# A change to a kernel

A Trainium2 kernel in raw Bass. Each change is traced through the code before it is run; then its result is given, and at the end why.

## The inputs

From the reference program:

~~~python
D_MODEL = 1024
BATCH = 1
SEQ = 256
DEPTH = 2
CONV_CH = D_MODEL // 4
CONV_WIDTH = 31
MOBA_HEADS = 4
MOBA_HEAD_DIM = D_MODEL // 16
MOBA_WIDTH = MOBA_HEADS * MOBA_HEAD_DIM
MOBA_BLOCK = 256
MOBA_TOPK = 3
MOBA_Q_CHUNK = 64
GLA_HEADS = 4
GLA_WIDTH = D_MODEL // 2
GLA_DV = GLA_WIDTH // GLA_HEADS
GLA_DK = GLA_DV // 2
GLA_GATE_RANK = 16
GLA_TAU = 16.0
GLA_CHUNK = 32
MIX_WIDTH = CONV_CH + MOBA_WIDTH + GLA_WIDTH
D_FF = 2816
FFN_CONV_WIDTH = 3
NORM_EPS = 1e-6
NEG_INF = -1e30
COL_A = 2 * CONV_CH
COL_B = 3 * MOBA_WIDTH
COL_C_Q = GLA_HEADS * GLA_DK
COL_C_K = GLA_HEADS * GLA_DK
COL_C_V = GLA_WIDTH
COL_C_G = GLA_GATE_RANK
COL_C_R = GLA_WIDTH
COL_C = COL_C_Q + COL_C_K + COL_C_V + COL_C_G + COL_C_R
IN_COLS = COL_A + COL_B + COL_C
CTX_LEN = 256
GRID_W = 64
HEAD_DIM = 64
N_HEADS = D_MODEL // HEAD_DIM
NA_HEADS = N_HEADS // 2
WA_HEADS = N_HEADS - NA_HEADS
WA_KV_HEADS = max(1, WA_HEADS // 4)
NA_KH = 8
NA_KW = 16
WA_WINDOW = 128
WA_BLOCK = 128
N_MOD = 9
def setup_inputs(seed=0):
    out = dict(first_inputs(seed))
    for name, value in second_inputs(seed + 1).items():
        if name != "x":
            out[name + "_2"] = value
    return out
def setup_inputs(seed=0):
    import zlib
    import numpy as np
    out = dict(_drawn_inputs(seed))
    spreads = {}
    factors = {'conv_b': 2.856,
     'conv_ln_b': 5.712,
     'ffn_conv_b': 2.914,
     'b_ada_2': 2.778,
     'norm_g_2': 8.0,
     'qk_norm_g_2': 8.0,
     'na_rpb_2': 8.0,
     'wa_sink_2': 8.0}
    for name, (base, spread) in spreads.items():
        noise = np.random.default_rng([zlib.crc32(name.encode()), seed]).standard_normal(out[name].shape)
        drawn = base * np.exp(spread * noise) if base else spread * noise
        out[name] = __import__('jax').numpy.asarray(drawn.astype(out[name].dtype))
    for name, factor in factors.items():
        out[name] = (out[name] * factor).astype(out[name].dtype)
    return out
~~~

## The kernel

This version passes the check below. Parts that the changes do not touch are left out, as marked.

~~~python
from contextlib import ExitStack
import numpy as np
import concourse.bass as bass
from concourse import mybir
F32 = mybir.dt.float32
F32R = mybir.dt.float32r
I32 = mybir.dt.int32
ALU = mybir.AluOpType
ACT = mybir.ActivationFunctionType
AX = mybir.AxisListType
P = 128
D = 1024
KT = D // P
SEQ = 256
CTX = 256
DEPTH = 2
# ... lines 17 to 23 left out
RING = 4
AHEAD = 3
UNIT = 1024
BURST = 2
ADA_RING = 2 * BURST
N_MOD = 9
MODS = N_MOD * KT
# ... lines 31 to 42 left out
for _l in range(DEPTH):
# ... lines 44 to 54 left out
    _col(f"b_ada{_l}", MODS)
# ... lines 56 to 61 left out
N_PAR = _n
# ... lines 63 to 67 left out
class Stage:
    def __init__(self, kind, n_units, at, l=0, N=SEQ, blk=0, which=0, m0=0, pairs=0, ffn=0, gate=None, n=0,
                 last=False):
        self.kind, self.n_units = kind, n_units
        self.l, self.N, self.blk, self.which = l, N, blk, which
        self.m0, self.pairs, self.ffn, self.gate = m0, pairs, ffn, gate
        self.n, self.last = n, last
        self.u = at["u"]
        self.tok = at["tok"]
        self.h = at["h"]
        self.rs = at["rs"]
        self.sq = at["sq"]
        self.nm = at["nm"]
        self.ia = at["ia"]
        self.hid = at["hid"]
        self.grp = at["grp"]
        self.sunk = at["sunk"]
        self.ada = at["ada"]
class Group:
    def __init__(self, i, tok, nk, q, k, v, scale=1.0, mask=None, sink=None, sinks=None, si=0, out=None, yi=0,
                 dst=None, ada=None):
        self.i, self.tok, self.nk, self.scale = i, tok, nk, scale
        self.q, self.k, self.v, self.mask = q, k, v, mask
        self.sink, self.sinks, self.si = sink, sinks, si
        self.out, self.yi, self.dst = out, yi, dst
        self.ada = ada
# ... lines 94 to 97 left out
def make_plan():
    c = dict(u=0, tok=0, h=0, rs=0, sq=0, nm=0, ia=0, hid=0, grp=0, sunk=0, ada=0)
    stages = []
    def add(kind, units=0, more=(), **kw):
        stages.append(Stage(kind, units, c, **kw))
        c["u"] += units
        for name, n in dict(more).items():
            c[name] += n
    def ffn(l, N, blk, which=0, gate=None):
# ... lines 107 to 113 stand in the diff
        n = 2 * BURST if blk == 1 or (l == 0 and which < 2) else 0
        add("norm", more=dict(tok=1, h=8, rs=1, sq=1, nm=1, ada=n), l=l, N=N, blk=blk, which=which, n=n)
# ... lines 116 to 122 stand in the diff
    add("final", more=dict(tok=1, rs=1, sq=1, ada=2 * BURST), l=0, N=SEQ, blk=1, n=2 * BURST)
    assert c["ada"] == MODS
    for l in range(DEPTH):
        last = l == DEPTH - 1
        n2 = SEQ if last else SEQ + CTX
        add("mods", l=l)
        norm(l, SEQ + CTX, 2, 0)
        ffn(l, SEQ + CTX, 2, 0, 0)
        norm(l, SEQ + CTX, 2, 1)
        add("in2", units=18, more=dict(tok=5, ia=4), l=l, last=last)
        n = 4 * 2 * 2 * (n2 // SEQ)
        add("att2", more=dict(tok=1 + 4 + 8 + n, rs=1, grp=n, sunk=n // 2, ada=0 if last else BURST * n), l=l, last=last)
        add("out", units=8, more=dict(tok=2), l=l, N=n2, blk=2, gate=1)
        norm(l, n2, 2, 2)
        ffn(l, n2, 2, 1, 2)
# ... lines 138 to 140 left out
def bcast_last(ap, n):
    return ap.unsqueeze(2).to_broadcast([ap.shape[0], ap.shape[1], n])
# ... lines 143 to 149 left out
def up_loop(eng, st, split, post):
    for j in range(4):
        split(st.u + j)
    def macro(k, more):
        for j in range(4):
            split(st.u + 4 * (1 + k) + j, more)
            post(j, st.tok + k, k + more)
    turns = (st.pairs - 1) // 2
# ... lines 158 to 164 left out
    for k in range(2 * turns, st.pairs - 1):
        macro(k, 0)
    for j in range(4):
        post(j, st.tok + st.pairs - 1, st.pairs - 1)
class Semaphores:
    def __init__(self, new):
# ... lines 171 to 177 left out
        self.ada_used = new("ada_used")
        self.evac = new("evac")
# ... lines 180 to 209 left out
        self.gate_min = new("gate_min")
# ... lines 211 to 219 left out
        self.attn_sb = new("attn_sb")
# ... lines 221 to 225 left out
        self.ln_out = new("ln_out")
        self.ln_act = new("ln_act")
        self.mix_y = new("mix_y")
# ... lines 229 to 234 left out
        self.ada_in = [new(f"ada_in{i}") for i in range(ADA_RING)]
def build_kernel(nc, xT, ctxT, wstream, adastream, par, const, imask, outT):
    with ExitStack() as ctx:
# ... lines 238 to 246 left out
        PAR = sb("PAR", [P, N_PAR])
        CON = sb("CON", [P, N_CONST])
        MASKI = sb("MASKI", [P, P], I32)
        MOD = sb("MOD", [P, DEPTH, MODS, 2])
# ... lines 251 to 264 left out
        base = (nc.sbuf_base + 31) // 32 * 32
# ... lines 266 to 278 left out
        Q = at("Q", 0, [P, 8, 512])
        KM = at("KM", 16 * K, [P, 5, 512])
# ... lines 281 to 292 left out
        HC = at("HC", 52 * K, [P, 2, HALO + SEQ])
# ... lines 294 to 309 left out
        def ps(tok):
            return psum[tok % 2]
        S = Semaphores(lambda name: ctx.enter_context(nc.semaphore(name)))
        raw_in, ada_in = S.raw_in, S.ada_in
# ... lines 314 to 316 left out
        def par1(name, i=0, rows=slice(0, P)):
            o = _par[name] + i
            return PAR[rows, o:o + 1]
        ident = con("ident", 128)
        N_LOADS = 5
        def gain_of(st, kt, half):
            if st.blk == 1:
                return par1(("mix_g", "ffn_g")[st.which] + str(st.l), kt)
            return GAIN[:, st.which, kt, half:half + 1]
        def shift_of(st, kt, half):
            return MOD[:, st.l, 3 * st.which * KT + kt, half:half + 1]
# ... lines 328 to 331 left out
        def groups1(st):
            out = []
            causal = con("causal", 512)
            for t in range(2):
                for qt in range(2):
                    out.append(Group(
                        i=st.grp + len(out), tok=st.tok + 1 + len(out), nk=SEQ, scale=0.125,
# ... lines 339 to 345 stand in the diff
            band = con("band", 512)
            bias = BT[:, :, :].rearrange("p (h e) c -> p h (e c)", e=6)
            for qt in range(2 if st.last else 4):
                for wa in range(2):
                    for t in range(4):
# ... lines 351 to 353 left out
                        g = Group(i=st.grp + n, tok=st.tok + 13 + n, yi=st.grp + n - 4 * DEPTH, nk=nk,
# ... lines 355 to 358 left out
                        if wa:
                            o = _par[f"sink{st.l}"] + 2 * t
                            g.sinks = PAR[:, o:o + 2]
                            g.sink = lambda h, o=o: PAR[:, o + h:o + h + 1]
                            g.si = st.sunk + sum(x.sink is not None for x in out)
# ... lines 364 to 368 left out
                        a = st.ada + BURST * n
                        g.ada = a if a < ADA_UNITS else None
# ... lines 371 to 376 left out
        def _(sp):
            sp.dma_start(X[:, :, 0:SEQ], xT).then_inc(S.loaded, 16)
            sp.dma_start(CON[:, :], const).then_inc(S.loaded, 16)
            sp.dma_start(PAR[:, :], par).then_inc(S.loaded, 16)
            sp.dma_start(X[:, :, SEQ:512], ctxT).then_inc(S.loaded, 16)
            sp.dma_start(MASKI[:, :], imask).then_inc(S.loaded, 16)
            def load(slot, unit, lo_needed):
                wait(sp, S.w_lo, lo_needed)
                sp.dma_start(W_raw[:, slot, :], wstream[bass.ds(unit * P, P), :]).then_inc(raw_in[slot], 16)
# ... lines 386 to 393 left out
            sp.wait_ge(S.evac, TOTAL["tok"])
# ... lines 395 to 397 left out
        def _(pool):
            for a in range(ADA_RING):
                pool.dma_start(A_raw[:, a, :], adastream[P * a:P * a + P, :]).then_inc(ada_in[a], 16)
            pool.memset(AT[:, :, :], 0.0).then_inc(S.at_zero, 1)
            with pool.Fori(1, ADA_UNITS // ADA_RING) as i:
                for j in range(ADA_RING):
                    pool.wait_ge(S.ada_used, i * ADA_RING + j - ADA_RING + 1)
                    pool.dma_start(A_raw[:, j, :], adastream[bass.ds(i * ADA_RING * P + j * P, P), :]).then_inc(ada_in[j], 16)
        @block.tensor
        def _(pe):
            def three(out, wl, wh, xl, xh, start, stop):
                pe.matmul(out, wl, xh, start=start, stop=False, skip_group_check=True)
                pe.matmul(out, wh, xl, start=False, stop=False, skip_group_check=True)
                return pe.matmul(out, wh, xh, start=False, stop=stop, skip_group_check=True)
            def open_token(tok):
                wait(pe, S.evac, tok - 1)
            def feat_unit(ub, m, tok, q, N, h_wait):
                slot = (ub) % RING
                pe.wait_ge(S.w_lo, ub + 1 + 4 * m)
                for t in range(2):
                    for k in range(4):
                        kt = 4 * (q % 2) + k
                        if h_wait is not None:
                            wait(pe, S.h_ready, h_wait(kt))
                        c = slice(256 * k + 128 * t, 256 * k + 128 * t + 128)
                        mm = three(ps(tok)[:, 2 * (q // 2) + t, 0:N], W_lo[:, slot, c], W_hi[:, slot, c],
                                   H_lo[:, kt, 0:N], H_hi[:, kt, 0:N], kt == 0, kt == KT - 1)
# ... lines 425 to 429 left out
            def token_macro(ub, tok, N, width):
                for q in range(2 * width):
                    slot = (ub + q) % RING
                    pe.wait_ge(S.w_lo, ub + q + 1)
                    for tt in range(N // P):
                        for k in range(4):
                            kt = 4 * (q % 2) + k
                            o = (q // 2) * 256
                            three_t(ps(tok)[:, tt, o:o + 256], kt, slice(P * tt, P * tt + P), slot,
# ... lines 439 to 441 left out
            def three_t(out, kt, tk, slot, w, start=None, stop=None):
                start = (kt == 0) if start is None else start
                stop = (kt == KT - 1) if stop is None else stop
                pe.matmul(out, H_lo[:, kt, tk], W_hi[:, slot, w], start=start, stop=False, skip_group_check=True)
                pe.matmul(out, H_hi[:, kt, tk], W_lo[:, slot, w], start=False, stop=False, skip_group_check=True)
                product.last = pe.matmul(out, H_hi[:, kt, tk], W_hi[:, slot, w], start=False, stop=stop,
# ... lines 448 to 460 stand in the diff
                    for i, b in enumerate(blocks):
                        mm = pe.matmul(ps(tok)[:, 0, width * c:width * c + width], b, rhs,
                                       start=(i == 0), stop=(i == len(blocks) - 1), skip_group_check=True)
                mm.then_inc(S.stats, 1)
            def spread(tok, st_rs, outs):
                pe.wait_ge(S.rstd, st_rs + 1)
                for out, src, rep in outs:
                    if rep == P:
                        mm = pe.transpose(out, src.to_broadcast([P, P]), ident)
                    for h in range(2 if rep == 64 else 0):
                        mm = pe.matmul(out[64 * h:64 * h + 64], src[:, h:h + 1].to_broadcast([P, 64]), ident,
                                       start=True, stop=True, skip_group_check=True)
                return mm
            def norm(st):
# ... lines 475 to 488 stand in the diff
                feat_macro(st.u, 0, tok, SEQ, hw)
                feat_macro(st.u + 4, 0, tok + 1, SEQ)
# ... lines 491 to 494 left out
                for kt in range(KT):
                    c = slice(P * kt, P * kt + P)
                    mm = three(ps(tok + 2)[:, 2, 0:SEQ], W_lo[:, ub % RING, c], W_hi[:, ub % RING, c],
                               H_lo[:, kt, 0:SEQ], H_hi[:, kt, 0:SEQ], kt == 0, kt == KT - 1)
# ... lines 499 to 503 left out
            def scores(g):
                open_token(g.tok)
                for h in range(2):
                    b = slice(64 * h, 64 * h + 64)
                    mm = pe.matmul(ps(g.tok)[:, h, 0:g.nk], g.q[b], g.k[b], start=True, stop=True,
                                   skip_group_check=True)
                mm.then_inc(S.scores, 1)
            def probs_t(g):
                pe.wait_ge(S.probs, g.i + 1)
                for h in range(2):
                    for kb in range(g.nk // P):
                        mm = pe.transpose(ps(g.tok)[:, 2 + h, P * kb:P * kb + P],
                                          PR[:, g.i % 2, h, P * kb:P * kb + P], ident)
# ... lines 517 to 524 stand in the diff
                        mm = pe.matmul(ps(g.tok)[64 * h:64 * h + 64, 0, 0:P], g.v(h, kb),
# ... lines 526 to 531 stand in the diff
                    probs_t(g)
                    if i + 1 < len(gs):
                        scores(gs[i + 1])
                    weighted(g)
            def att1(st):
                l, tok = st.l, st.tok
                open_token(tok)
                pe.wait_ge(S.evac, tok)
                for t in range(2):
                    o = _par[f"gate_w{l}"] + P * t
# ... lines 542 to 547 stand in the diff
                pe.wait_ge(S.gla_in, l + 1)
                for tt in range(2):
                    for t in range(2):
# ... lines 551 to 553 left out
                for tt in range(2):
                    for pair in range(2):
                        for par_ in range(2):
# ... lines 557 to 559 left out
                            mm = pe.matmul(ps(tok)[:, 1 + par_, c:c + P], KG[b, pair, tk], QG[b, pair, tk],
                                           start=True, stop=True, skip_group_check=True)
# ... lines 562 to 565 left out
                for c in range(NCH - 1):
                    r = slice(CHUNK * (c % 4), CHUNK * (c % 4) + CHUNK)
                    for h in range(4):
                        o = (c // 4) * 256 + (h // 2) * 128
                        mm = pe.matmul(ps(tok)[64 * (h % 2):64 * (h % 2) + 64, c % 4, o:o + P],
# ... lines 571 to 576 stand in the diff
                pe.wait_ge(S.state, 16 * (l + 1))
                for h in range(4):
                    b = slice(64 * (h % 2), 64 * (h % 2) + 64)
                    for tt in range(2):
                        o = (h // 2) * SEQ + tt * P
                        pe.matmul(ps(tok)[:, h % 2, o:o + P], VG[:, tt, P * h:P * h + P],
                                  AT[:, 4 * (h % 2) + 2 * tt + h // 2, :], start=True, stop=False,
                                  skip_group_check=True)
                        for c in range(4 * tt, 4 * tt + 4):
# ... lines 586 to 588 left out
                            mm = pe.matmul(ps(tok)[:, h % 2, o2:o2 + CHUNK], ST[b, c, h // 2, :],
                                           QG[b, h // 2, CHUNK * c:CHUNK * c + CHUNK], start=False,
                                           stop=(c == 4 * tt + 3), skip_group_check=True)
                mm.then_inc(S.gla_o, 1)
                tok += 1
                open_token(tok)
                pe.wait_ge(S.tap, 2 * TAPS * (l + 1))
                for t in range(2):
# ... lines 597 to 605 stand in the diff
                tok += 1
                open_token(tok)
# ... lines 608 to 613 stand in the diff
                mm.then_inc(S.rstd_b, 1)
                tok += 1
                open_token(tok)
# ... lines 617 to 622 stand in the diff
                mm.then_inc(S.rstd_b, 1)
            def out_proj(st):
                wait(pe, S.h_ready, st.h)
                pe.wait_ge(S.evac, st.tok)
                for m in range(2):
                    feat_macro(st.u + 4 * m, 0, st.tok + m, st.N)
            def up(st):
                hw = lambda kt: st.h - 8 + kt + 1
# ... lines 631 to 644 stand in the diff
                    with pe.Fori(0, rest // 2) as i:
                        for b in range(2):
                            macro(st.tok + 1 + b, st.u + 4 * (1 + b), 2 * i, st.tok + b + 2 * i)
# ... lines 648 to 651 left out
                for m in range(1 + 2 * (rest // 2), st.pairs):
                    macro(st.tok + m, st.u + 4 * m, 0, st.tok + m - 1)
            def down(st):
                for hf in range(2):
                    tok = st.tok + hf
                    open_token(tok)
                    for j in range(st.pairs):
                        u = st.u + hf * st.pairs + j
                        pe.wait_ge(S.w_lo, u + 1)
                        pe.wait_ge(S.hid_ready, st.hid - st.pairs + j + 1)
                        for k in range(2):
                            for t in range(4):
                                c = slice(512 * k + P * t, 512 * k + P * t + P)
                                x = slice((2 * j + k) * st.N, (2 * j + k + 1) * st.N)
                                mm = three(ps(tok)[:, t, 0:st.N], W_lo[:, u % RING, c], W_hi[:, u % RING, c],
                                           HID_lo[:, x], HID_hi[:, x], j + k == 0, j == st.pairs - 1 and k == 1)
                        mm.then_inc(S.units_done, 1)
            def in2(st):
# ... lines 670 to 678 left out
                for q in range(2):
                    u = st.u + 16 + q
                    pe.wait_ge(S.w_lo, u + 1)
                    for k in range(4):
                        kt = 4 * q + k
                        c = slice(256 * k, 256 * k + P)
                        three(ps(tok)[:, 0, :], W_lo[:, u % RING, c], W_hi[:, u % RING, c],
                              H_lo[:, kt, :], H_hi[:, kt, :], kt == 0, kt == KT - 1)
# ... lines 687 to 692 left out
            def att2(st):
# ... lines 694 to 699 left out
                pe.wait_ge(S.rstd, st.rs + 1)
# ... lines 701 to 732 left out
        def _(act):
# ... lines 734 to 742 left out
            def rstd0(rs, n):
                act.wait_ge(S.var, rs + 1)
                act.activation(L_[:, 0:n], V_[:, 0:n], ACT.Ln).then_inc(S.log_var, 1)
                act.wait_ge(S.log_var, rs + 1)
                act.activation(R0[:, 0:n], L_[:, 0:n], ACT.Exp, scale=-0.5).then_inc(S.rstd0, 1)
            def norm(st):
                N = st.N
                wait(act, S.evac, st.tok)
# ... lines 751 to 807 left out
            def att1(st):
# ... lines 809 to 826 left out
                act.wait_ge(S.evac, st.tok + 5)
                act.activation(SQA[:, 2:4, :], OM[:, :, :], ACT.Square).then_inc(S.squared, 1)
                rstd0(st.rs + 1, 8)
                act.wait_ge(S.evac, st.tok + 8)
                act.activation(SQA[:, 4:8, :], OG[:, :, :], ACT.Square).then_inc(S.squared, 1)
                rstd0(st.rs + 2, 8)
                act.wait_ge(S.ln_out, l + 1)
# ... lines 834 to 838 left out
                act.wait_ge(S.mix_y, 2 * l + 1)
                act.activation(H_hi[:, 2:4, 0:SEQ], Y[:, 2:4, :], ACT.Copy).then_inc(S.mix_hi, 1)
                act.wait_ge(S.mix_y, 2 * l + 2)
# ... lines 842 to 845 left out
            def up(st):
                N = st.N
                if st.blk == 1:
                    def post(j, t, m):
# ... lines 850 to 857 left out
                        if j == 1:
                            act.wait_ge(S.evac, st.tok + 1 + m)
                            act.activation(SG[:, 0:2 * SEQ], U[:, 0:2, :].rearrange("p a b -> p (a b)"), ACT.Silu)\
                               .then_inc(S.silued, 1)
                        if j == 2:
                            act.wait_ge(S.hid_f32, st.hid + m + 1)
                            act.activation(HID_hi[:, bass.ds(512 * m, 512)], HF[:, 0:512], ACT.Copy)\
                               .then_inc(S.hid_hi, 1)
                else:
                    def post(j, t, m):
# ... lines 868 to 871 left out
                        if j == 2:
                            act.wait_ge(S.evac, st.tok + 1 + m)
                            act.activation(HID_hi[:, bass.ds(2 * N * m, 2 * N)], HF[:, 0:2 * N], ACT.Copy)\
# ... lines 875 to 891 left out
            def att2(st):
                rstd0(st.rs, 2 * len(qk_cols(st)))
                groups(groups2(st))
            table = dict(norm=norm, final=norm, in1=in1, att1=att1, out=plain, down=plain, up=up, in2=in2, att2=att2)
            act.wait_ge(S.loaded, 16 * N_LOADS)
            c = _par["cond"]
            act.activation(SC[:, :, :].rearrange("p a b -> p (a b)"), PAR[:, c:c + 16], ACT.Silu)\
# ... lines 899 to 905 left out
        def _(dve):
# ... lines 907 to 918 left out
            def rstd(rs, src, n, size, eps):
                dve.wait_ge(S.stats, rs + 1)
                dve.tensor_scalar(V_[:, 0:n], src, 1.0 / size, eps, ALU.mult, ALU.add).then_inc(S.var, 1)
                dve.wait_ge(S.rstd0, rs + 1)
                step(dve.scalar_tensor_tensor(T_[:, 0:n], R0[:, 0:n], -0.5, R0[:, 0:n], ALU.mult, ALU.mult))
                step(dve.tensor_tensor(T_[:, 0:n], T_[:, 0:n], V_[:, 0:n], ALU.mult))
                dve.scalar_tensor_tensor(RS[:, 0:n], T_[:, 0:n], 1.5, R0[:, 0:n], ALU.add, ALU.mult)\
                   .then_inc(S.rstd, 1)
# ... lines 927 to 944 stand in the diff
                    dve.wait_ge(S.gain_ready, st.l + 1)
                rstd(st.rs, ps(tok)[:, 0, 0:N // P], N // P, D, EPS)
                dve.wait_ge(S.rstd_b, st.sq + 1)
                wait(dve, S.evac, st.tok)
                if st.kind == "final":
                    for kt in range(KT):
# ... lines 951 to 954 left out
                for kt in range(KT):
# ... lines 956 to 960 left out
                if not st.n:
                    release(S.scaled, 8 * st.nm + 8)
                for kt in range(KT):
                    dve.wait_ge(S.h_hi, 8 * st.nm + kt + 1)
                    for hf in halves(N):
                        c = slice(SEQ * hf, SEQ * hf + SEQ)
                        if st.blk == 1:
                            a = dve.tensor_tensor(H_lo[:, kt, c], TMP[:, kt, c], H_hi[:, kt, c].bitcast(F32),
                                                  ALU.subtract)
                        else:
                            a = dve.scalar_tensor_tensor(H_lo[:, kt, c], TMP[:, kt, c], shift_of(st, kt, hf),
                                                         H_hi[:, kt, c].bitcast(F32), ALU.add, ALU.subtract)
# ... lines 973 to 976 left out
            def maxima(g):
# ... lines 978 to 980 left out
                if g.mask is not None:
                    w = g.mask.shape[2]
                    step(dve.tensor_tensor(ps(g.tok)[:, 0:2, 0:w], ps(g.tok)[:, 0:2, 0:w], g.mask, ALU.add))
                if g.sink is None and g.scale == 1.0:
                    dve.tensor_reduce(NM[:, b, :], sc, AX.X, ALU.max, negate=True).then_inc(S.negmax, 1)
                else:
                    step(dve.tensor_reduce(NM[:, b, :], sc, AX.X, ALU.max, negate=True))
                    if g.sink is None:
# ... lines 989 to 992 left out
            def normalise(g):
                dve.wait_ge(S.probs_exp, g.i + 1)
                b = g.i % 2
                if g.sink is not None:
                    dve.wait_ge(S.sink_exp, g.si + 1)
                    step(dve.tensor_tensor(SM[:, b, :], SM[:, b, :], ES[:, b, :], ALU.add))
# ... lines 999 to 1002 left out
            def result(g):
                if g.out is None:
                    dve.wait_ge(S.pv, g.i + 1)
                    a = dve.tensor_copy(g.dst, ps(g.tok)[:, 0, 0:P])
                else:
# ... lines 1008 to 1014 stand in the diff
                maxima(gs[0])
                if extra:
# ... lines 1017 to 1026 left out
            def in1(st):
# ... lines 1028 to 1030 left out
                def tap():
# ... lines 1032 to 1036 left out
                    src = HC[:, t, k:k + SEQ]
                    if k == 0:
                        dve.tensor_scalar(AC[:, t, :], src, w, par1(f"conv_b{l}", t), ALU.mult, ALU.add)\
                           .then_inc(S.tap, 1)
                    else:
                        dve.wait_ge(S.tap, t0 + n - 1)
                        dve.scalar_tensor_tensor(AC[:, t, :], src, w, AC[:, t, :], ALU.mult, ALU.add)\
                           .then_inc(S.tap, 1)
                for j in range(st.n_units + 1):
                    if j < st.n_units:
                        split(u + j)
                    if j == 4:
# ... lines 1049 to 1051 left out
                        dve.tensor_tensor(HC[:, :, HALO:HALO + SEQ], ps(tok)[:, 0:2, 0:SEQ], SGM[:, :, :], ALU.mult)\
                           .then_inc(S.evac, 1)
                        dve.wait_ge(S.evac, tok + 1)
                    if j == 8:
                        done(u + 8)
                        dve.tensor_copy(Q[:, 0:2, 0:SEQ], ps(tok + 1)[:, 0:2, 0:SEQ])
                        dve.tensor_copy(KM[:, 0:2, 0:SEQ], ps(tok + 1)[:, 2:4, 0:SEQ]).then_inc(S.evac, 1)
                    if j == 11:
                        done(u + 11)
                        dve.tensor_copy(V[:, 0:2, 0:SEQ], ps(tok + 2)[:, 0:2, 0:SEQ])
                        dve.tensor_copy(GG[0:16, :], ps(tok + 2)[0:16, 2, 0:SEQ]).then_inc(S.evac, 1)
                    if j == 15:
                        done(u + 15)
                        dve.tensor_copy(QG[:, :, :], ps(tok + 3)[:, 0:2, 0:SEQ])
                        dve.tensor_copy(KG[:, :, :], ps(tok + 3)[:, 2:4, 0:SEQ]).then_inc(S.evac, 1)
                    if j == 19:
                        done(u + 19)
                        dve.tensor_copy(VG[:, :, :], ps(tok + 4)[:, 0:2, :]).then_inc(S.evac, 1)
# ... lines 1070 to 1074 left out
                release(S.in_act, st.ia + 1)
            def att1(st):
                l, tok = st.l, st.tok
                dve.wait_ge(S.evac, tok)
                dve.wait_ge(S.gate_abs, 2 * (l + 1))
                lg = ps(tok)[:, 0, :].rearrange("p (t n) -> p t n", t=2)
# ... lines 1081 to 1087 stand in the diff
                    for t in range(2):
                        a = dve.tensor_tensor_scan(GS[:, t, :], con("reset", 256), LA[:, t, :], 0.0, ALU.mult, ALU.add)
                    step(a)
# ... lines 1091 to 1105 left out
                dve.wait_ge(S.attnT, l + 1)
                dve.wait_ge(S.at_zero, 1)
                for par_ in range(2):
# ... lines 1109 to 1115 stand in the diff
                    dve.memset(ST[:, 0, pair, :], 0.0).then_inc(S.state, 1)
                for c in range(NCH - 1):
                    for pair in range(2):
                        ds = ps(tok)[:, c % 4, (c // 4) * 256 + pair * 128:(c // 4) * 256 + pair * 128 + P]
                        dve.wait_ge(S.state, 16 * l + 2 * c + pair + 1)
# ... lines 1121 to 1126 stand in the diff
                dve.tensor_copy(OG[:, 0:2, :], ps(tok)[:, 0, :].rearrange("p (t n) -> p t n", t=2))
                dve.tensor_copy(OG[:, 2:4, :], ps(tok)[:, 1, :].rearrange("p (t n) -> p t n", t=2))\
                   .then_inc(S.evac, 1)
# ... lines 1130 to 1133 left out
                rstd(st.rs, ps(tok)[:, 0, 0:2], 2, 2 * P, LN_EPS)
                dve.wait_ge(S.rstd_b, st.sq + 1)
                for t in range(2):
# ... lines 1137 to 1143 stand in the diff
                for t in range(2):
# ... lines 1145 to 1151 stand in the diff
                for i, h in enumerate((0, 2, 1, 3)):
# ... lines 1153 to 1159 stand in the diff
                a.then_inc(S.mix_y, 1)
                for i, (a_, b_, n) in enumerate(((0, 2, 2), (2, 4, 2), (4, 8, 4))):
                    dve.wait_ge(S.mix_hi, 3 * l + i + 1)
# ... lines 1163 to 1165 left out
            def update(st, tok, m, end):
                done(end)
                dve.wait_ge(S.evac, tok)
                if st.blk == 1:
                    dve.tensor_tensor(X[:, 4 * m:4 * m + 4, 0:SEQ], ps(tok)[:, :, 0:SEQ],
                                      X[:, 4 * m:4 * m + 4, 0:SEQ], ALU.add).then_inc(S.evac, 1)
                else:
                    for t in range(4):
                        for hf in halves(st.N):
                            c = slice(SEQ * hf, SEQ * hf + SEQ)
                            a = dve.scalar_tensor_tensor(X[:, 4 * m + t, c], ps(tok)[:, t, c],
                                                         GATE[:, st.gate, 4 * m + t, hf:hf + 1],
                                                         X[:, 4 * m + t, c], ALU.mult, ALU.add)
                    a.then_inc(S.evac, 1)
# ... lines 1180 to 1185 left out
            def down(st):
                n = st.pairs
# ... lines 1188 to 1192 left out
            def up(st):
                N = st.N
                if st.blk == 1:
                    def post(j, t, m):
                        if j == 0:
                            o = _par[f"ffn_conv{st.l}"]
                            for k in (1, 2):
                                for b in range(4):
                                    if k == 1:
                                        dve.wait_ge(S.biased, 4 * (st.hid) + 4 * m + b + 1)
                                    else:
                                        dve.wait_ge(S.conv1, 4 * (st.hid) + 4 * m + b + 1)
                                    c = o + 4 * b + 16 * m + 2 - k
                                    a = dve.scalar_tensor_tensor(U[:, b, k:SEQ], ps(t)[:, b, 0:SEQ - k],
# ... lines 1207 to 1214 stand in the diff
                                              ALU.mult).then_inc(S.hid_f32, 1)
                        if j == 3:
                            dve.wait_ge(S.hid_hi, st.hid + m + 1)
                            c = bass.ds(512 * m, 512)
                            dve.tensor_tensor(HID_lo[:, c], HF[:, 0:512], HID_hi.bitcast(F32)[:, c], ALU.subtract)\
                               .then_inc(S.hid_ready, 1)
                else:
                    def post(j, t, m):
                        if j == 1:
                            dve.wait_ge(S.silued, st.hid + m + 1)
                            wait(dve, S.hid_ready, st.hid + m)
                            dve.tensor_tensor(HF[:, 0:2 * N].rearrange("p (a b) -> p a b", a=2),
                                              SG[:, 0:2 * N].rearrange("p (a b) -> p a b", a=2),
                                              ps(t)[:, 2:4, 0:N], ALU.mult).then_inc(S.evac, 1)
                        if j == 3:
                            dve.wait_ge(S.hid_hi, st.hid + m + 1)
                            c = bass.ds(2 * N * m, 2 * N)
# ... lines 1232 to 1234 left out
            def mods(st):
                l = st.l
                dve.wait_ge(S.evac, st.tok)
                m9 = MOD[:, l, :, :].rearrange("p (j k) b -> p j k b", j=N_MOD)
                for w in range(3):
                    o = _par[f"norm_g{l}"] + 8 * w
                    g = bcast_last(PAR[:, o:o + 8], 2)
                    step(dve.tensor_scalar(GAIN[:, w, :, :], m9[:, 3 * w + 1, :, :], 1.0, None, ALU.add))
# ... lines 1243 to 1246 left out
            def in2(st):
                u, tok = st.u, st.tok
                nq = SEQ if st.last else 512
                for j in range(st.n_units + 1):
                    if j < st.n_units:
                        split(u + j)
                    if j in (4, 8, 12):
                        dve.wait_ge(S.in_act, st.ia + j // 4)
                        m = j // 4 - 1
                        dst = (Q[:, 0:4, 0:nq], Q[:, 4:8, 0:nq], KM[:, 0:4, :])[m]
                        dve.tensor_copy(dst, ps(tok + m)[:, :, 0:(nq if m < 2 else 512)]).then_inc(S.evac, 1)
                    if j == 16:
                        done(u + 16)
                        dve.tensor_copy(V[:, :, 0:512], ps(tok + 3)[:, :, :]).then_inc(S.evac, 1)
                    if j == 18:
                        dve.wait_ge(S.in_act, st.ia + 4)
                        dve.tensor_copy(KM[:, 4, :], ps(tok + 4)[:, 0, :])
                        dve.tensor_copy(V[:, :, 512:640], ps(tok + 4)[:, 1, :].rearrange("p (t n) -> p t n", t=4))\
                           .then_inc(S.evac, 1)
            def att2(st):
# ... lines 1267 to 1269 left out
                dve.wait_ge(S.evac, tok)
                rstd(st.rs, ps(tok)[:, 0, 0:n], n, 64, EPS)
                release(S.rstd, st.rs + 1)
                for b, (dst, gi, scale, w) in enumerate(((Q[:, 0:4, 0:nq], 0, 0.125, nq), (Q[:, 4:8, 0:nq], 2, 0.125, nq),
# ... lines 1274 to 1281 left out
                    dve.scalar_tensor_tensor(dst, dst, gcol, ps(tok + 1 + b)[:, 0:k, 0:w], ALU.mult, ALU.mult)\
                       .then_inc(S.evac, 1)
                    dve.wait_ge(S.evac, tok + 2 + b)
# ... lines 1285 to 1292 left out
                dve.tensor_tensor(KM[:, 4, 0:SEQ], KM[:, 4, 0:SEQ], ROT[:, 4, :], ALU.add).then_inc(S.roped, 1)
                tok += 5
                o = _par["c_colmask"]
                for b in range(8):
                    dve.wait_ge(S.bias_ps, 8 * l + b + 1)
                    src = ps(tok + b)[:, 0, 0:384].rearrange("p (c n) -> p n c", n=48)
                    dve.tensor_tensor(BT[:, :, 8 * b:8 * b + 8], src, bcast_mid(CON[:, o + 8 * b:o + 8 * b + 8], 48),
                                      ALU.add).then_inc(S.evac, 1)
                dve.wait_ge(S.evac, tok + 8)
# ... lines 1302 to 1353 left out
        for n, src in (("conv_b", "conv_b"), ("ln_g", "conv_ln_g"), ("ln_b", "conv_ln_b"), ("moba_g", "moba_out_g"),
                       ("gate_b", "gla_gate_b"), ("gla_g", "gla_out_g")):
# ... lines 1356 to 1383 left out
    for st in PLAN:
# ... lines 1385 to 1437 left out
~~~

## The check

Each version is built for the chip and then run in the instruction-level simulator with its race detector on. The run must end, and the outputs must be finite and agree with the reference within bounds. A version can fail by a data race, a semaphore race, a deadlock, NaN or inf, wrong values, a read of memory that it has not written, or a refusal by the build. The simulator fills memory that was never written with NaN and refuses most reads of bytes that still belong to an earlier tile.

## Change 1, to the kernel above

~~~diff
--- before.py
+++ after.py
@@ -107,7 +107,7 @@
         groups = [PAIRS] if N == SEQ else [6, 5]
         m0 = 0
         for g in groups:
-            add("up", units=4 * g, more=dict(tok=g, hid=g, ada=BURST * g if blk == 1 else 0), l=l, N=N, blk=blk, m0=m0, pairs=g, ffn=which)
+            add("up", units=4 * g, more=dict(tok=g, hid=g), l=l, N=N, blk=blk, m0=m0, pairs=g, ffn=which)
             add("down", units=2 * g, more=dict(tok=2), l=l, N=N, blk=blk, m0=m0, pairs=g, gate=gate, ffn=which)
             m0 += g
     def norm(l, N, blk, which):
@@ -116,7 +116,7 @@
     for l in range(DEPTH):
         norm(l, SEQ, 1, 0)
         add("in1", units=23, more=dict(tok=6, ia=1), l=l)
-        add("att1", more=dict(tok=11, h=8, rs=3, sq=3, grp=4, ada=2 * BURST), l=l)
+        add("att1", more=dict(tok=11, h=8, rs=3, sq=3, grp=4, ada=13 * BURST), l=l)
         add("out", units=8, more=dict(tok=2), l=l, N=SEQ, blk=1)
         norm(l, SEQ, 1, 1)
         ffn(l, SEQ, 1)
@@ -339,7 +339,7 @@
                         q=Q[:, t, P * qt:P * qt + P], k=KM[:, t, 0:SEQ],
                         v=lambda h, kb, t=t: V[:, kb, 64 * (2 * t + h):64 * (2 * t + h) + 64],
                         mask=bcast_mid(causal[:, SEQ * qt:SEQ * qt + SEQ], 2), dst=OM[:, t, P * qt:P * qt + P],
-                        ada=st.ada + BURST * len(out) if len(out) < 2 else None))
+                        ada=st.ada + BURST * (1 + len(out))))
             return out
         def groups2(st):
             out = []
@@ -448,13 +448,13 @@
                                          skip_group_check=True)
             def last_of_unit():
                 product.last.then_inc(S.units_done, 1)
-            def ada_burst(out, a, m=0, start=True):
-                for j in range(BURST):
+            def ada_burst(out, a, n=BURST):
+                for j in range(n):
                     slot = (a + j) % ADA_RING
-                    pe.wait_ge(ada_in[slot], 16 * (a // ADA_RING + 1) + 8 * m)
+                    pe.wait_ge(ada_in[slot], 16 * ((a + j) // ADA_RING + 1))
                     for kt in range(KT):
                         mm = pe.matmul(out[:, 2 * j:2 * j + 2], A_raw[:, slot, P * kt:P * kt + P], SC[:, kt, :],
-                                       start=start and kt == 0, stop=kt == KT - 1, skip_group_check=True)
+                                       start=(kt == 0), stop=(kt == KT - 1), skip_group_check=True)
                     mm.then_inc(S.ada_used, 1)
             def stats(tok, cols, rhs, width):
                 for c, blocks in enumerate(cols):
@@ -475,14 +475,16 @@
                 tok = st.tok
                 tts = st.N // P
                 open_token(tok)
+                if st.n:
+                    ada_burst(ps(tok)[:, 2, :], st.ada)
                 pe.wait_ge(S.squared, st.sq + 1)
                 stats(tok, [[SQ[:, kt, P * tt:P * tt + P] for kt in range(KT)] for tt in range(tts)],
                       con("ones", 1), 1)
+                if st.n:
+                    ada_burst(ps(tok)[:, 3, :], st.ada + BURST)
                 mm = spread(tok, st.rs, [(ps(tok)[:, 1, P * tt:P * tt + P], RS[:, tt:tt + 1], P)
                                          for tt in range(tts)])
                 mm.then_inc(S.rstd_b, 1)
-                for b in range(0, st.n, BURST):
-                    ada_burst(ps(tok)[:, 2, 2 * b:], st.ada + b)
             def in1(st):
                 tok = st.tok
                 hw = lambda kt: st.h - 8 + kt + 1
@@ -517,8 +519,6 @@
                 mm.then_inc(S.probsT, 1)
             def weighted(g):
                 pe.wait_ge(S.probsT_sb, g.i + 1)
-                if g.ada is not None:
-                    ada_burst(ps(g.tok)[:, 2, :], g.ada)
                 for h in range(2):
                     n = g.nk // P
                     for kb in range(n):
@@ -526,6 +526,8 @@
                                        PTS[:, g.i % 2, h, P * kb:P * kb + P], start=(kb == 0), stop=(kb == n - 1),
                                        skip_group_check=True)
                 mm.then_inc(S.pv, 1)
+                if g.ada is not None:
+                    ada_burst(ps(g.tok)[:, 2, :], g.ada)
             def groups(gs):
                 scores(gs[0])
                 for i, g in enumerate(gs):
@@ -542,6 +544,7 @@
                     mm = pe.matmul(ps(tok)[:, 0, SEQ * t:SEQ * t + SEQ], PAR[0:16, o:o + P], GG[0:16, :],
                                    start=True, stop=True, skip_group_check=True)
                 mm.then_inc(S.gate_logits, 1)
+                ada_burst(ps(tok)[:, 1, :], st.ada)
                 groups(groups1(st))
                 tok += 5
                 open_token(tok)
@@ -571,6 +574,7 @@
                                        KDT[r, c // 4, 64 * h:64 * h + 64], VG[r, c // 4, P * h:P * h + P],
                                        start=True, stop=True, skip_group_check=True)
                 mm.then_inc(S.d_state, 1)
+                ada_burst(ps(tok - 1)[:, 3, :], st.ada + 5 * BURST, 2 * BURST)
                 tok += 1
                 open_token(tok)
                 pe.wait_ge(S.attn_sb, l + 1)
@@ -597,9 +601,11 @@
                     mm = pe.matmul(ps(tok)[:, 2, 0:SEQ], con("mean256", 128), AC[:, t, :], start=(t == 0),
                                    stop=(t == 1), skip_group_check=True)
                 mm.then_inc(S.mu, 1)
+                ada_burst(ps(tok)[:, 3, :], st.ada + 7 * BURST)
                 pe.wait_ge(S.squared, st.sq + 1)
                 stats(tok, [[SQA[:, t, P * tt:P * tt + P] for t in range(2)] for tt in range(2)],
                       con("ones", 1), 1)
+                ada_burst(ps(tok)[:, 3, 2 * BURST:], st.ada + 8 * BURST)
                 mm = spread(tok, st.rs, [(ps(tok)[:, 1, P * tt:P * tt + P], RS[:, tt:tt + 1], P)
                                          for tt in range(2)])
                 mm.then_inc(S.rstd_b, 1)
@@ -608,6 +614,7 @@
                 pe.wait_ge(S.squared, st.sq + 2)
                 stats(tok, [[SQA[:, 2 + t, P * tt:P * tt + P]] for t in range(2) for tt in range(2)],
                       con("two", 2), 2)
+                ada_burst(ps(tok)[:, 3, :], st.ada + 9 * BURST, 2 * BURST)
                 mm = spread(tok, st.rs + 1, [(ps(tok)[:, 1, SEQ * t + P * tt:SEQ * t + P * tt + P],
                                               RS[:, 4 * t + 2 * tt:4 * t + 2 * tt + 2], 64)
                                              for t in range(2) for tt in range(2)])
@@ -617,6 +624,7 @@
                 pe.wait_ge(S.squared, st.sq + 3)
                 stats(tok, [[SQA[:, 4 + t, P * tt:P * tt + P]] for t in range(4) for tt in range(2)],
                       con("ones", 1), 1)
+                ada_burst(ps(tok)[:, 3, :], st.ada + 11 * BURST, 2 * BURST)
                 mm = spread(tok, st.rs + 2, [(ps(tok)[:, 1 + t // 2, SEQ * (t % 2) + P * tt:SEQ * (t % 2) + P * tt + P],
                                               RS[:, 2 * t + tt:2 * t + tt + 1], P)
                                              for t in range(4) for tt in range(2)])
@@ -631,14 +639,9 @@
                 def macro(m_tok, ub, m, evac_base):
                     wait(pe, S.evac, evac_base)
                     for q in range(4):
-                        burst(m_tok, q, m)
                         feat_unit(ub + q, m, m_tok, q, st.N, None)
-                def burst(tok, q, m):
-                    if q == 3 and st.blk == 1:
-                        ada_burst(ps(tok)[:, 3, SEQ:SEQ + 2 * BURST], st.ada + BURST * (tok - st.tok), m, start=False)
                 open_token(st.tok)
                 for q in range(4):
-                    burst(st.tok, q, 0)
                     feat_unit(st.u + q, 0, st.tok, q, st.N, hw if q < 2 else None)
                 rest = st.pairs - 1
                 if rest // 2 > 1:
@@ -927,18 +930,17 @@
             def release(sem, value):
                 dve.wait_ge(sem, value)
                 dve.sem_inc(S.evac, 1)
-            def modulation(src, a, m=0):
+            def modulation(src, a, n=BURST):
+                dve.wait_ge(S.ada_used, a + n)
                 l, t = divmod(a, MODS)
+                assert t + n <= MODS
                 o = _par[f"b_ada{l}"] + t
-                dst = MOD[:, l, bass.ds(t + BURST * m, BURST), :]
-                return dve.tensor_tensor(dst, src.rearrange("p (a b) -> p a b", b=2),
-                                         bcast_last(PAR[:, bass.ds(o + BURST * m, BURST)], 2), ALU.add)
+                return dve.tensor_tensor(MOD[:, l, t:t + n, :], src[:, 0:2 * n].rearrange("p (a b) -> p a b", b=2),
+                                         bcast_last(PAR[:, o:o + n], 2), ALU.add)
             def bursts(st):
-                for b in range(0, st.n, BURST):
-                    dve.wait_ge(S.ada_used, st.ada + st.n)
-                    a = modulation(ps(st.tok)[:, 2, 2 * b:2 * b + 2 * BURST], st.ada + b)
                 if st.n:
-                    a.then_inc(S.evac, 1)
+                    modulation(ps(st.tok)[:, 2, :], st.ada)
+                    modulation(ps(st.tok)[:, 3, :], st.ada + BURST).then_inc(S.evac, 1)
             def norm(st):
                 N, tok = st.N, st.tok
                 if st.blk == 2:
@@ -1008,7 +1010,7 @@
                     dve.wait_ge(S.y_hi, g.yi + 1)
                     a = dve.tensor_tensor(H_lo[g.out], ps(g.tok)[:, 0, 0:P], H_hi[g.out].bitcast(F32), ALU.subtract)
                 if g.ada is not None:
-                    a = modulation(ps(g.tok)[:, 2, 0:2 * BURST], g.ada)
+                    a = modulation(ps(g.tok)[:, 2, :], g.ada)
                 a.then_inc(S.evac, 1)
             def groups(gs, extra=()):
                 extra = list(extra)
@@ -1081,7 +1083,7 @@
                 for t in range(2):
                     b = par1(f"gate_b{l}", t)
                     dve.tensor_scalar(LA[:, t, :], lg[:, t, :], b, 0.0, ALU.add, ALU.min).then_inc(S.gate_min, 1)
-                release(S.gate_min, 2 * (l + 1))
+                modulation(ps(tok)[:, 1, :], st.ada).then_inc(S.evac, 1)
                 def cumulate():
                     dve.wait_ge(S.gate_l, l + 1)
                     step(dve.tensor_tensor(LA[:, :, :], LA[:, :, :], EN[:, :, :], ALU.subtract))
@@ -1109,7 +1111,6 @@
                     a = dve.copy_predicated(AT[:, 4 * par_:4 * par_ + 4, :], bcast_mid(MASKI[:, :], 4),
                                             ps(tok)[:, 1 + par_, :].rearrange("p (t n) -> p t n", t=4))
                 a.then_inc(S.attn_sb, 1)
-                release(S.attn_sb, l + 1)
                 tok += 1
                 dve.wait_ge(S.d_state, l + 1)
                 for pair in range(2):
@@ -1121,6 +1122,7 @@
                         e = CHUNK * c + CHUNK - 1
                         dve.scalar_tensor_tensor(ST[:, c + 1, pair, :], ST[:, c, pair, :], EG[:, pair, e:e + 1], ds,
                                                  ALU.mult, ALU.add).then_inc(S.state, 1)
+                modulation(ps(tok - 1)[:, 3, :], st.ada + 5 * BURST, 2 * BURST).then_inc(S.evac, 1)
                 release(S.state, 16 * (l + 1))
                 tok += 1
                 dve.wait_ge(S.gla_o, l + 1)
@@ -1137,7 +1139,7 @@
                     a = dve.scalar_tensor_tensor(TMPA[:, t, :], AC[:, t, :], par1(f"ln_g{l}", t),
                                                  ps(tok)[:, 1, 0:SEQ], ALU.mult, ALU.mult)
                 a.then_inc(S.ln_out, 1)
-                release(S.ln_out, l + 1)
+                modulation(ps(tok)[:, 3, :], st.ada + 7 * BURST, 2 * BURST).then_inc(S.evac, 1)
                 tok += 1
                 rstd(st.rs + 1, ps(tok)[:, 0, 0:8], 8, 64, EPS)
                 dve.wait_ge(S.rstd_b, st.sq + 2)
@@ -1145,7 +1147,7 @@
                     a = dve.scalar_tensor_tensor(Y[:, 2 + t, :], OM[:, t, :], par1(f"moba_g{l}", t),
                                                  ps(tok)[:, 1, SEQ * t:SEQ * t + SEQ], ALU.mult, ALU.mult)
                 a.then_inc(S.mix_y, 1)
-                release(S.mix_y, 2 * l + 1)
+                modulation(ps(tok)[:, 3, :], st.ada + 9 * BURST, 2 * BURST).then_inc(S.evac, 1)
                 tok += 1
                 rstd(st.rs + 2, ps(tok)[:, 0, 0:8], 8, P, EPS)
                 dve.wait_ge(S.rstd_b, st.sq + 3)
@@ -1153,7 +1155,7 @@
                     a = dve.scalar_tensor_tensor(OG[:, i, :], OG[:, i, :], par1(f"gla_g{l}", h),
                                                  ps(tok)[:, 1 + i // 2, SEQ * (i % 2):SEQ * (i % 2) + SEQ],
                                                  ALU.mult, ALU.mult)
-                a.then_inc(S.evac, 1)
+                modulation(ps(tok)[:, 3, :], st.ada + 11 * BURST, 2 * BURST).then_inc(S.evac, 1)
                 dve.wait_ge(S.evac, tok + 1)
                 for i, h in enumerate((0, 2, 1, 3)):
                     a = dve.tensor_tensor(Y[:, 4 + h, :], OG[:, i, :], SR[:, h, :], ALU.mult)
@@ -1207,8 +1209,7 @@
                                                                  PAR[:, bass.ds(c, 1)], U[:, b, k:SEQ], ALU.mult, ALU.add)
                                     if k == 1:
                                         a.then_inc(S.conv1, 1)
-                            base = st.ada + BURST * (t - st.tok)
-                            modulation(ps(t)[:, 3, SEQ:SEQ + 2 * BURST], base, m - (t - st.tok)).then_inc(S.evac, 1)
+                            a.then_inc(S.evac, 1)
                         if j == 2:
                             dve.wait_ge(S.silued, st.hid + m + 1)
                             dve.tensor_tensor(HF[:, 0:512], SG[:, 0:512], U[:, 2:4, :].rearrange("p a b -> p (a b)"),
~~~

### Trace

1. The hunks, in order.
- `up` loses its `ada` count; `att1` goes from `2 * BURST` to `13 * BURST`.
- `groups1`: all four groups get `ada=st.ada + BURST*(1+len(out))`.
- `ada_burst(out, a, n)`: per-unit slot wait, no `m`, always `start=(kt == 0)`.
- `norm` on PE: bursts into bank 2 before the stats and bank 3 before the spread.
- `weighted`: the burst into bank 2 follows the PV products.
- `att1` on PE: bursts into bank 1 (token 0), bank 3 of `ps(tok - 1)` after `d_state`, and bank 3 of the last three tokens.
- `up` on PE: bursts removed.
- `modulation(src, a, n)` waits `S.ada_used` itself; `bursts` reads banks 2 and 3.
- `att1` on DVE: `release` of `gate_min`, `attn_sb`, `ln_out` and `mix_y` removed; modulations carry `S.evac` instead, one of them just before `release(S.state, ...)`.
- `up` on DVE: `evac` sits on the last convolution step.

2. Counts. Block 1 has two norms per layer at 4 units, so 16 over two layers; `att1` gives 2 * 26 = 52; `final` gives 4. The total is 72, and `MODS` is 9 * 8 = 72, so `assert c["ada"] == MODS` holds. Within `att1` the units are 0-1, 2-9 over four groups, 10-13, 14-15, 16-17, 18-21, 22-25: 26 without gap or repeat. In block 2, layer 0, the units are 72-75, 76-79, then 32 groups of 2 up to 143. No call crosses a multiple of 72, so the new assert holds.

3. Ring. In layer 0 `st.ada` is 4, so the `d_state` burst has a = 14: slots 2, 3, 0, 1, with waits 16*4, 16*4, 16*5, 16*5. The Pool refill of unit a waits `ada_used >= a - 3`, that is, until unit a-4 has been used. The first trip (a = 0) waits for 16 on slots 0 and 1. One load per slot is outstanding, so each multiple of 16 names one load. A burst of four needs only earlier units released, so no cycle arises here.

4. `norm`. Does bank 2 or 3 collide? Stats use bank 0 and the spread bank 1. DVE's first modulation waits `ada_used >= a + 2`, so bank 2 is finished. The second waits for two more. Each unit closes its eight matmuls before the next `start` clears the bank's written bits, so no open sum is lost.

5. Token 0 of `att1`. Logits fill bank 0, the burst bank 1. The removed `release(S.gate_min, ...)` also made DVE wait for `LA`. Does `cumulate` read `LA` too early? It waits `gate_l`, which need not follow `gate_min`. However, `groups` calls `maxima(gs[0])` first, and its mask is not None, so `step(dve.tensor_tensor(...))` waits for a DVE operation later than both `LA` writes. The Trainium skill's VectorE page reports that one intervening Vector operation already removes such a stale read. Here there are several and a wait.

6. Groups. `weighted` waits `probsT_sb` before anything, so the transposed probabilities in bank 2 have been taken. PV writes bank 0, then the burst writes bank 2; `result` reads bank 0 after `pv`, and bank 2 after `ada_used`. Different banks throughout. `evac` moves onto the modulation behind the `OM` copy in the same FIFO, so `act.wait_ge(S.evac, st.tok + 5)` covers `OM`.

7. Tokens 5 and 6. Eleven tokens: 0 gate, 1-4 groups, 5 attention, 6 `d_state`, 7 `gla_o`, 8, 9, 10. The increment of `tok` between attention and `d_state` is left out, but the total of 11 needs it, so `ps(tok - 1)` is token 5. Token 5's QG/KG scores lie in banks 1 and 2. The transposes' bank is not shown, but `d_state` consumes `KDT`, so bank 3 would have been read by then. `open_token` for token 6 needs `evac >= st.tok + 5`, which still comes from the groups. No deadlock: PE bursts before it opens token 7.

8. Who increments `evac` for tokens 5 and 6? DVE now runs:
`modulation(ps(tok - 1)[:, 3, :], ...).then_inc(S.evac, 1)`
`release(S.state, 16 * (l + 1))`
and `release` is `dve.wait_ge(sem, value)` then `dve.sem_inc(S.evac, 1)`. Does the wait cover the modulation? The value 16(l+1) is reached by 2 memsets and 14 `scalar_tensor_tensor` steps, the last of which precedes the modulation. So at l = 0 `state` can be 16 while the modulation is still running or just issued. The release wait then passes without it.

9. Is `sem_inc` held behind the modulation by the queue? The Trainium skill's PSUM page separates engine instructions from sequencer-only ones, semaphore operations included, and says the sequencer waits only for dispatch of earlier instructions, not completion. So the plain increment can land before the increment attached to the modulation. Before the change both increments here were `sem_inc` on one sequencer, each behind its own wait, hence ordered.

10. Values, with base st.tok = T. After the groups, `evac` is T+5. Two increments are pending, modulation (token 5) and release (token 6). PE's `open_token` of token 7 waits for T+6. Either increment can bring it to T+6. If the `sem_inc` does so, token 7, which shares PSUM with token 5, opens while DVE may still be reading token 5's bank 3. Do bytes overlap? `gla_o` writes `ps(tok)[:, h % 2, ...]`, banks 0 and 1, so bank 3 is not struck at once. PE's other waits (`attn_sb`, `state`) do not cover the modulation either. The fault is therefore in the semaphore: one wait, two unordered increments.

11. Tokens 8 to 10. Mean in bank 2, stats in bank 0, spreads in banks 1 and 2 at most; bank 3 is free. The burst at `[:, 3, 2*BURST:]` writes columns 4-7 after columns 0-3, and the modulation reads 0-7 after all four units. These `evac` increments all sit on DVE operations, in FIFO order, and the last is followed by `dve.wait_ge(S.evac, tok + 1)`. `TMPA` and `Y` are announced by `ln_out` and `mix_y`, whose increments stay.

12. `up`. With the bursts gone bank 3 belongs to `feat_unit` alone. `a` at k = 2, b = 3 is the last reader of `ps(t)` in the loop, so `evac` on it closes the token.

13. Weighing. Counts, ring, banks and the removed waits close. What remains is the pair of `evac` increments at `d_state`: an operation's completion followed by a bare `sem_inc` whose only guard is already satisfied. It occurs in each layer, and the PE wait for T+6 can be met by either. The forecast is a reported semaphore race; values would likely be right otherwise. The doubt is whether the simulator treats `sem_inc` as ordered behind the preceding DVE operation.

Verdict before the run: it fails with a semaphore race (chance of passing: 25 in 100).

### Result

The version failed with a semaphore race.

~~~text
SemaphoreRace: PE (I-1097) waits for semaphore $108 evac >= 13, which can be met by DVE (I-16810) (incremented it to 13) and also by DVE (I-16812) (incremented it to 14): on hardware the wait may pass after either.
~~~

## Trying a fix

Steps 8 to 10 found this. With T = 7, `evac >= 13` is `open_token` of token 7; DVE I-16810 is the token 5 modulation, I-16812 the `sem_inc` inside `release(S.state, ...)`. A DVE wait on `evac` between them must supply the missing order.

~~~diff
--- before.py
+++ after.py
@@ -1124,4 +1124,5 @@
                                                  ALU.mult, ALU.add).then_inc(S.state, 1)
                 modulation(ps(tok - 1)[:, 3, :], st.ada + 5 * BURST, 2 * BURST).then_inc(S.evac, 1)
+                dve.wait_ge(S.evac, tok)
                 release(S.state, 16 * (l + 1))
                 tok += 1
~~~

Here `tok` is T + 6, so DVE waits for 13, which only the completed modulation supplies, and its `sem_inc` to 14 follows. No cycle arises: the burst behind the modulation is issued before token 7 opens. The other moved `evac` increments sit on DVE operations, and no bare increment follows one without a wait. The remaining risk is a second fault, hidden so far, around the removed releases or the new bursts. Chance of passing: 80 in 100.

The patched version passed the check.

The pass confirms that a DVE wait on `evac` orders the bare increment behind the modulation, in the simulator; the patched version was not run on a chip. It cures the fault and keeps every burst. With it, DVE issues nothing further until the modulation has completed.

## Why change 1 failed

The message shows the rule at work: here, with increments of 1 on `evac`, an increment that the wait does not count must be ordered after the wait or after the increments that the wait counts. The wait for 13 counts the modulation's increment and not the `sem_inc`, which was ordered after neither. Before the change both were `sem_inc` on one sequencer, each behind its own wait, which kept them in order.

On a chip the wait could pass early, but the printed lines show no damage: `gla_o` writes banks 0 and 1 while the modulation reads bank 3, and `attn_sb` and `state` guard its inputs. No chip run shows this.

The trace in hindsight. Steps 8 to 10 decided it, and they hold. Recounted: 16 + 52 + 4 = 72 units, 26 per `att1`, and slots 2, 3, 0, 1 from unit 14. Step 7 rested on left-out lines for the PE `tok` increment and for the transposes' bank; the DVE's `tok += 1` is printed. The result settles step 13's doubt: the simulator does not treat `sem_inc` as ordered behind the preceding DVE operation. The pass of the patched version agrees with the closings of steps 2 to 7, 11 and 12 in the simulator.

To carry over. When an increment moves from a bare `sem_inc` onto an engine operation, look for a wait that counts this increment and not the next bare `sem_inc` on the same semaphore. That `sem_inc` must come behind an explicit drain or a wait that cannot pass before the operation has completed, or be ordered after the wait that does not count it.
